# Rescheduling of the background adaLN modulation work inside the second layer's FFN up-projection

A Trainium2 kernel in Tile, reviewed for correctness before it was run.

## The reference

~~~python
import numpy as np
import jax, jax.numpy as jnp
from jax import lax
D_MODEL = 1024
BATCH = 1
SEQ = 512
DEPTH = 2
GRID_W = 64
CTX_LEN = 256
EPS = 1e-6
NA_HEADS = 8
NA_HEAD_DIM = 64
NA_WIDTH = NA_HEADS * NA_HEAD_DIM
NA_KH = 8
NA_KW = 16
HG_HEADS = 4
HG_KEY_DIM = 128
HG_VAL_DIM = 128
HG_KEY = HG_HEADS * HG_KEY_DIM
HG_VAL = HG_HEADS * HG_VAL_DIM
HG_CHUNK = 32
D_FF = 2816
CONV_W = 3
N_EVEN = (DEPTH + 1) // 2
N_ODD = DEPTH // 2
EV_SIZES = [NA_WIDTH, NA_WIDTH, NA_WIDTH, HG_KEY, HG_KEY, HG_KEY, HG_VAL, HG_VAL]
EV_IN = sum(EV_SIZES)
EV_SPLITS = [int(s) for s in np.cumsum(EV_SIZES)[:-1]]
EV_MIX = NA_WIDTH + HG_VAL
kernel_name = "hybrid_na_hgrn2_shortconv_dit_block"
def rms_norm(x, w):
    xf = x.astype(jnp.float32)
    y = xf * lax.rsqrt(jnp.mean(xf * xf, axis=-1, keepdims=True) + EPS)
    return (y * w.astype(jnp.float32)).astype(x.dtype)
def modulate(h, shift, scale):
    return h * (1.0 + scale[:, None, :]) + shift[:, None, :]
def dwconv3(h, w, b):
    hp = jnp.pad(h, ((0, 0), (1, 1), (0, 0)))
    return hp[:, :-2] * w[0] + hp[:, 1:-1] * w[1] + hp[:, 2:] * w[2] + b
def neighbourhood_attention(q, k, v, k_ctx, v_ctx, rpb):
    b, s, h, d = q.shape
    rows = s // GRID_W
    kh = min(NA_KH, rows)
    kw = NA_KW
    scale = d ** -0.5
    cols = np.arange(GRID_W)
    col_start = np.clip(cols - kw // 2, 0, GRID_W - kw)
    col_idx = col_start[:, None] + np.arange(kw)[None, :]
    col_rel = col_idx - cols[:, None] + (NA_KW - 1)
    rpb_c = rpb.astype(jnp.float32)[:, :, col_rel]
    qg = q.reshape(b, rows, GRID_W, h, d)
    kg = k.reshape(b, rows, GRID_W, h, d)
    vg = v.reshape(b, rows, GRID_W, h, d)
    def row_block(args):
        r, q_row = args
        r0 = jnp.clip(r - kh // 2, 0, rows - kh)
        k_rows = lax.dynamic_slice_in_dim(kg, r0, kh, axis=1)
        v_rows = lax.dynamic_slice_in_dim(vg, r0, kh, axis=1)
        k_nb = k_rows[:, :, col_idx]
        v_nb = v_rows[:, :, col_idx]
        row_rel = r0 + jnp.arange(kh) - r + (NA_KH - 1)
        bias = rpb_c[:, row_rel].transpose(0, 2, 1, 3)
        s_loc = jnp.einsum('bqhd,brqwhd->bhqrw', q_row, k_nb).astype(jnp.float32) * scale + bias[None]
        s_ctx = jnp.einsum('bqhd,bkhd->bhqk', q_row, k_ctx).astype(jnp.float32) * scale
        logits = jnp.concatenate([s_loc.reshape(b, h, GRID_W, kh * kw), s_ctx], axis=-1)
        p = jax.nn.softmax(logits, axis=-1).astype(v.dtype)
        p_loc = p[..., :kh * kw].reshape(b, h, GRID_W, kh, kw)
        p_ctx = p[..., kh * kw:]
        return (jnp.einsum('bhqrw,brqwhd->bqhd', p_loc, v_nb)
                + jnp.einsum('bhqk,bkhd->bqhd', p_ctx, v_ctx))
    out = lax.map(row_block, (jnp.arange(rows), qg.transpose(1, 0, 2, 3, 4)))
    return out.transpose(1, 0, 2, 3, 4).reshape(b, s, h, d)
def context_attention(q, k, v):
    s = jnp.einsum('bqhd,bkhd->bhqk', q, k).astype(jnp.float32) * (q.shape[-1] ** -0.5)
    p = jax.nn.softmax(s, axis=-1).astype(v.dtype)
    return jnp.einsum('bhqk,bkhd->bqhd', p, v)
def hgrn2_scan(q, k, v, log_f, s0):
    b, h, l, _ = q.shape
    n = l // HG_CHUNK
    def to_chunks(t):
        return t.reshape(b, h, n, HG_CHUNK, t.shape[-1]).transpose(2, 0, 1, 3, 4)
    causal_in_chunk = jnp.tril(jnp.ones((HG_CHUNK, HG_CHUNK), dtype=bool))
    def step(state, inp):
        qc, kc, vc, gc = inp
        bcum = jnp.cumsum(gc, axis=2)
        btot = bcum[:, :, -1:]
        qe = qc * jnp.exp(bcum)
        ke = kc * jnp.exp(-bcum)
        att = jnp.where(causal_in_chunk, jnp.einsum('bhtk,bhsk->bhts', qe, ke), 0.0)
        o = jnp.einsum('bhtk,bhkv->bhtv', qe, state) + jnp.einsum('bhts,bhsv->bhtv', att, vc)
        kd = kc * jnp.exp(btot - bcum)
        new_state = jnp.exp(btot)[:, :, 0, :, None] * state + jnp.einsum('bhsk,bhsv->bhkv', kd, vc)
        return new_state, o
    s_end, o = lax.scan(step, s0, (to_chunks(q), to_chunks(k), to_chunks(v), to_chunks(log_f)))
    return o.transpose(1, 2, 0, 3, 4).reshape(b, h, l, v.shape[-1]), s_end
def hgrn2_final_state(k, v, log_f):
    bcum = jnp.cumsum(log_f, axis=2)
    return jnp.einsum('bhtk,bhtv->bhkv', k * jnp.exp(bcum[:, :, -1:] - bcum), v)
def _heads(a, dh):
    b, l, _ = a.shape
    return a.astype(jnp.float32).reshape(b, l, -1, dh).transpose(0, 2, 1, 3)
def _hg_gates(f_pres, i, lb):
    v = _heads(i, HG_VAL_DIM)
    dirs = []
    for d, f_pre in enumerate(f_pres):
        lbd = lb[d].astype(jnp.float32).reshape(HG_HEADS, 1, HG_KEY_DIM)
        fg = lbd + (1.0 - lbd) * jax.nn.sigmoid(_heads(f_pre, HG_KEY_DIM))
        dirs.append((1.0 - fg, jnp.log(fg)))
    return v, dirs
def _hg_readout(o, g, norm_w):
    b, _, l, _ = o.shape
    o = o * lax.rsqrt(jnp.mean(o * o, axis=-1, keepdims=True) + EPS)
    o = o * norm_w.astype(jnp.float32).reshape(HG_HEADS, 1, HG_VAL_DIM)
    o = o.transpose(0, 2, 1, 3).reshape(b, l, HG_VAL)
    return (o * jax.nn.silu(g.astype(jnp.float32))).astype(g.dtype)
def hgrn2_mixer(q, fs, i, g, cq, cfs, ci, cg, lb, norm_w, with_ctx_out):
    v, dirs = _hg_gates(fs, i, lb)
    vc, dirs_c = _hg_gates(cfs, ci, lb)
    qh = jax.nn.silu(_heads(q, HG_KEY_DIM))
    if with_ctx_out:
        cqh = jax.nn.silu(_heads(cq, HG_KEY_DIM))
    b = q.shape[0]
    zero_state = jnp.zeros((b, HG_HEADS, HG_KEY_DIM, HG_VAL_DIM), jnp.float32)
    o_lat = jnp.zeros_like(qh[..., :HG_VAL_DIM])
    o_ctx = None
    for d in range(2):
        tr = (lambda a: jnp.flip(a, axis=2)) if d == 1 else (lambda a: a)
        k, lf = dirs[d]
        kc, lfc = dirs_c[d]
        if with_ctx_out:
            oc, s_ctx = hgrn2_scan(tr(cqh), tr(kc), tr(vc), tr(lfc), zero_state)
            o_ctx = tr(oc) if o_ctx is None else o_ctx + tr(oc)
        else:
            s_ctx = hgrn2_final_state(tr(kc), tr(vc), tr(lfc))
        ol, _ = hgrn2_scan(tr(qh), tr(k), tr(v), tr(lf), s_ctx)
        o_lat = o_lat + tr(ol)
    y = _hg_readout(o_lat, g, norm_w)
    y_ctx = _hg_readout(o_ctx, cg, norm_w) if with_ctx_out else None
    return y, y_ctx
def even_mixer(h, h_ctx, w_in, w_out, rpb, lb, hg_norm_w, with_ctx_out):
    b, s, _ = h.shape
    na_q, na_k, na_v, hg_q, hg_ff, hg_fb, hg_i, hg_g = jnp.split(h @ w_in, EV_SPLITS, axis=-1)
    cna_q, cna_k, cna_v, chg_q, chg_ff, chg_fb, chg_i, chg_g = jnp.split(h_ctx @ w_in, EV_SPLITS, axis=-1)
    def nh(a):
        return a.reshape(a.shape[0], a.shape[1], NA_HEADS, NA_HEAD_DIM)
    a_lat = neighbourhood_attention(nh(na_q), nh(na_k), nh(na_v), nh(cna_k), nh(cna_v), rpb)
    g_lat, g_ctx = hgrn2_mixer(hg_q, (hg_ff, hg_fb), hg_i, hg_g,
                               chg_q, (chg_ff, chg_fb), chg_i, chg_g, lb, hg_norm_w, with_ctx_out)
    y = jnp.concatenate([a_lat.reshape(b, s, NA_WIDTH), g_lat], axis=-1) @ w_out
    y_ctx = None
    if with_ctx_out:
        a_ctx = context_attention(nh(cna_q), nh(cna_k), nh(cna_v))
        y_ctx = jnp.concatenate([a_ctx.reshape(b, h_ctx.shape[1], NA_WIDTH), g_ctx], axis=-1) @ w_out
    return y, y_ctx
def short_conv_mixer(h, w_in, conv_w, conv_b, w_out):
    gate_b, gate_c, u = jnp.split(h @ w_in, 3, axis=-1)
    return (gate_b * dwconv3(gate_c * u, conv_w, conv_b)) @ w_out
def conv_ffn(h, w_up, conv_w, conv_b, w_down):
    a, val = jnp.split(h @ w_up, 2, axis=-1)
    return (jax.nn.gelu(dwconv3(a, conv_w, conv_b), approximate=False) * val) @ w_down
def setup_inputs(seed: int = 0) -> dict:
    key = jax.random.key(seed)
    ks = jax.random.split(key, 24)
    f32 = jnp.float32
    nrm = lambda k, shape, s: jax.random.normal(k, shape, f32) * s
    D = D_MODEL
    return {
        "x": nrm(ks[0], (BATCH, SEQ, D), 1.0),
        "c": nrm(ks[1], (BATCH, D), 1.0),
        "ctx": nrm(ks[2], (BATCH, CTX_LEN, D), 1.0),
        "c_ctx": nrm(ks[3], (D,), 1.0),
        "ada_w": nrm(ks[4], (DEPTH, D, 6 * D), 0.5 * D ** -0.5),
        "ada_b": nrm(ks[5], (DEPTH, 6 * D), 0.02),
        "norm_mix_w": 1.0 + nrm(ks[6], (DEPTH, D), 0.02),
        "norm_ffn_w": 1.0 + nrm(ks[7], (DEPTH, D), 0.02),
        "ev_w_in": nrm(ks[8], (N_EVEN, D, EV_IN), D ** -0.5),
        "ev_w_out": nrm(ks[9], (N_EVEN, EV_MIX, D), EV_MIX ** -0.5),
        "na_rpb": nrm(ks[10], (N_EVEN, NA_HEADS, 2 * NA_KH - 1, 2 * NA_KW - 1), 0.1),
        "hg_lb_logits": nrm(ks[11], (N_EVEN + 1, 2, HG_KEY), 0.1),
        "hg_norm_w": 1.0 + nrm(ks[12], (N_EVEN, HG_VAL), 0.02),
        "od_w_in": nrm(ks[13], (N_ODD, D, 3 * D), D ** -0.5),
        "od_conv_w": nrm(ks[14], (N_ODD, CONV_W, D), CONV_W ** -0.5),
        "od_conv_b": nrm(ks[15], (N_ODD, D), 0.02),
        "od_w_out": nrm(ks[16], (N_ODD, D, D), D ** -0.5),
        "ffn_w_up": nrm(ks[17], (DEPTH, D, 2 * D_FF), D ** -0.5),
        "ffn_conv_w": nrm(ks[18], (DEPTH, CONV_W, D_FF), CONV_W ** -0.5),
        "ffn_conv_b": nrm(ks[19], (DEPTH, D_FF), 0.02),
        "ffn_w_down": nrm(ks[20], (DEPTH, D_FF, D), D_FF ** -0.5),
        "final_norm_w": 1.0 + nrm(ks[21], (D,), 0.02),
    }
def reference(x, c, ctx, c_ctx, ada_w, ada_b, norm_mix_w, norm_ffn_w, ev_w_in, ev_w_out,
              na_rpb, hg_lb_logits, hg_norm_w, od_w_in, od_conv_w, od_conv_b, od_w_out,
              ffn_w_up, ffn_conv_w, ffn_conv_b, ffn_w_down, final_norm_w):
    lb_all = jnp.cumsum(jax.nn.softmax(hg_lb_logits.astype(jnp.float32), axis=0), axis=0)[:N_EVEN]
    silu_c = jax.nn.silu(c)
    silu_cc = jax.nn.silu(c_ctx)[None]
    xc = ctx
    for layer in range(DEPTH):
        j = layer // 2
        is_even = layer % 2 == 0
        ctx_feeds_later = any(l % 2 == 0 for l in range(layer + 1, DEPTH))
        mod = silu_c @ ada_w[layer] + ada_b[layer]
        shift_m, scale_m, gate_m, shift_f, scale_f, gate_f = jnp.split(mod, 6, axis=-1)
        if is_even or ctx_feeds_later:
            mod_c = silu_cc @ ada_w[layer] + ada_b[layer]
            cshift_m, cscale_m, cgate_m, cshift_f, cscale_f, cgate_f = jnp.split(mod_c, 6, axis=-1)
            h_ctx = modulate(rms_norm(xc, norm_mix_w[layer]), cshift_m, cscale_m)
        h = modulate(rms_norm(x, norm_mix_w[layer]), shift_m, scale_m)
        if is_even:
            y, y_ctx = even_mixer(h, h_ctx, ev_w_in[j], ev_w_out[j], na_rpb[j], lb_all[j],
                                  hg_norm_w[j], ctx_feeds_later)
        else:
            y = short_conv_mixer(h, od_w_in[j], od_conv_w[j], od_conv_b[j], od_w_out[j])
            y_ctx = (short_conv_mixer(h_ctx, od_w_in[j], od_conv_w[j], od_conv_b[j], od_w_out[j])
                     if ctx_feeds_later else None)
        x = x + gate_m[:, None, :] * y
        h = modulate(rms_norm(x, norm_ffn_w[layer]), shift_f, scale_f)
        x = x + gate_f[:, None, :] * conv_ffn(h, ffn_w_up[layer], ffn_conv_w[layer],
                                              ffn_conv_b[layer], ffn_w_down[layer])
        if ctx_feeds_later:
            xc = xc + cgate_m[:, None, :] * y_ctx
            hc = modulate(rms_norm(xc, norm_ffn_w[layer]), cshift_f, cscale_f)
            xc = xc + cgate_f[:, None, :] * conv_ffn(hc, ffn_w_up[layer], ffn_conv_w[layer],
                                                     ffn_conv_b[layer], ffn_w_down[layer])
    return rms_norm(x, final_norm_w)
_drawn_inputs = setup_inputs
def setup_inputs(seed=0):
    import zlib
    import numpy as np
    out = dict(_drawn_inputs(seed))
    spreads = {}
    factors = {'ctx': 2.713,
     'norm_mix_w': 4.603,
     'norm_ffn_w': 5.914,
     'na_rpb': 8.0,
     'hg_lb_logits': 8.0,
     'hg_norm_w': 8.0,
     'od_conv_b': 64.0,
     'ffn_conv_b': 8.0,
     'final_norm_w': 7.726}
    for name, (base, spread) in spreads.items():
        noise = np.random.default_rng([zlib.crc32(name.encode()), seed]).standard_normal(out[name].shape)
        drawn = base * np.exp(spread * noise) if base else spread * noise
        out[name] = __import__('jax').numpy.asarray(drawn.astype(out[name].dtype))
    for name, factor in factors.items():
        out[name] = (out[name] * factor).astype(out[name].dtype)
    return out
~~~

## The kernel before

This version read memory that it had not written, or went out of bounds:

~~~text
RuntimeError: Attempt to read data for sbuf tensor mod_77 (id: 11) accessed memory that's uninitialized
~~~

Parts that the change does not touch are left out, as marked.

~~~python
from contextlib import ExitStack
import numpy as np
import concourse.bass as bass
import concourse.tile as tile
from concourse import mybir
from concourse._compat import with_exitstack
F32 = mybir.dt.float32
F32R = mybir.dt.float32r
BF16 = mybir.dt.bfloat16
I32 = mybir.dt.int32
AF = mybir.ActivationFunctionType
ALU = mybir.AluOpType
AX = mybir.AxisListType
PSUM = bass.MemoryType.PSUM
P = 128
D = 1024
KT = D // P
T = 512
TC = 256
FF = 2816
FT = FF // P
EPS = 1e-6
NEG = -1e30
WPAD = 47
# ... lines 25 to 28 left out
class Weights:
# ... lines 30 to 40 left out
    def _load(self):
        raw = self.pool.tile([P, 2048], F32, tag="wraw", name=f"wraw{self.nload}", bufs=2)
# ... lines 43 to 51 left out
    def conv(self):
# ... lines 53 to 63 left out
        if self.spare:
            pool, th, tl = self.spare.pop(0)
            hi = pool.tile([P, 1024], F32R, tag=th, name=f"whi{self.nsub}")
            lo = pool.tile([P, 1024], F32R, tag=tl, name=f"wlo{self.nsub}")
        else:
            hi = self.pool.tile([P, 1024], F32R, tag="whi", name=f"whi{self.nsub}", bufs=3)
            lo = self.pool.tile([P, 1024], F32R, tag="wlo", name=f"wlo{self.nsub}", bufs=3)
# ... lines 71 to 77 left out
    HOME = {"A11": ("a", 0), "S1": ("a", 1), "A12": ("b", 0), "W1": ("c", None), "S2": ("d", 0), "S4": ("d", 1),
            "S3": ("e", 0), "A22": ("e", 1), "W2": ("f", None)}
    def _block(self, c, nm):
        V = self.nc.vector
        quarters = self.raw[c][0]
        A21, A22, A11, A12 = (quarters[:, 0, 512 * i : 512 * i + 512] for i in range(4))
        if nm == "S1":
            s3 = self.pool.tile([P, 512], F32, tag="ws3", name=f"ws3{self.nsub}", bufs=1)
# ... lines 86 to 98 left out
        if z in (None, 0):
            self.half[key] = [self.pool.tile([P, 1024], F32R, tag=t, name=f"{t}{self.nsub}", bufs=3) for t in ("whi", "wlo")]
# ... lines 101 to 114 left out
class Weave:
# ... lines 116 to 133 left out
    def drain(self, until=None):
        while self.tasks and not (until and until()):
            self.t = max(self.t, min(t[0] for t in self.tasks) - 1)
            self.tick()
@with_exitstack
def backbone(ctx: ExitStack, tc: tile.TileContext, a, out, dump=None):
    nc = tc.nc
    V, S, G, TE = nc.vector, nc.scalar, nc.gpsimd, nc.tensor
    def dbg(name, ap):
        if dump is not None and name in dump:
            nc.sync.dma_start(dump[name], ap)
    x, ctxt = a["xT"], a["ctxT"]
# ... lines 146 to 149 left out
    cp = ctx.enter_context(tc.tile_pool(name="cp", bufs=1))
    wp = ctx.enter_context(tc.tile_pool(name="wp", bufs=2))
    ap_ = ctx.enter_context(tc.tile_pool(name="ap_", bufs=1))
    zp = ctx.enter_context(tc.tile_pool(name="zp", bufs=1))
    yp = ctx.enter_context(tc.tile_pool(name="yp", bufs=1))
# ... lines 155 to 192 left out
    cst = cp.tile([P, 769], F32, name="cst")
    ident, sel = cst[:, 0:128], cst[:, 128:256]
    smask = cst[:, 256:769]
    hgm = cp.tile([P, 256], I32, name="hgm")
    ones = cp.tile([P, P], F32, name="ones")
    epsc = cp.tile([P, 1], F32, name="epsc")
    V.memset(ones[:], 1.0)
    V.memset(epsc[:], EPS)
    vec = cp.tile([P, 372], F32, name="vec")
    pv, abT, fcv = vec[:, 0:100], vec[:, 100:196], (vec[:, 196:284], vec[:, 284:372])
    mod = cp.tile([P, 3, 48], F32, name="mod")
    sil = cp.tile([P, 8, 32], F32, name="sil")
    oml = cp.tile([P, 8], F32, name="oml")
    noml = cp.tile([P, 8], F32, name="noml")
    amul = cp.tile([P, 5, KT], F32, name="amul")
    rowv = lambda i, n: pv[:, i : i + n]
    m1 = ExitStack()
    mp = m1.enter_context(tc.tile_pool(name="mp", bufs=1))
    y0 = [yp.tile([P, 2, T], F32R, tag=f"y{k}", name=f"h0_{k}") for k in range(KT)]
    h0 = [(t[:, 0], t[:, 1]) for t in y0]
    hc4 = [mp.tile([P, 4, TC], F32R, tag="hc", name=f"hc{i}", bufs=4) for i in range(4)]
    hch = lambda k: hc4[k // 4][:, k % 4]
    hcl = lambda k: hc4[2 + k // 4][:, k % 4]
    qf = [mp.tile([P, T], F32, tag=f"qh{i}", name=f"qh{i}", bufs=1)[:] for i in range(4)]
# ... lines 217 to 219 left out
    def gate(h, src):
        t = zp.tile([P, T], F32, tag=f"z{4 + h}", name=f"gg{h}")
# ... lines 222 to 231 left out
    def rms(srcs, n, nm, pool, aux):
        acc = pool.tile([P, n], F32, tag="sqa" + nm, name="sqa" + nm, bufs=1)
        for k in range(KT):
# ... lines 235 to 237 left out
            sq = pool.tile([P, n], F32, tag="sq" + nm, name=f"sq{nm}{k}", bufs=4)
# ... lines 239 to 247 left out
    def modulated(hi, lo, u, c, k):
        A, B = amul[:, c, k : k + 1], mod[:, 2 * c, k : k + 1]
# ... lines 250 to 253 left out
    kvp = mx.enter_context(tc.tile_pool(name="kvp", bufs=1, reuse_waits="tile"))
# ... lines 255 to 263 left out
    with ExitStack() as st:
        sp = st.enter_context(tc.tile_pool(name="sp", bufs=1))
        sa = st.enter_context(tc.tile_pool(name="sa", bufs=1, space=PSUM))
        aux_t = lambda nm: sa.tile([P, T], F32, tag="aux", name=nm, bufs=2)
        xs = [zp.tile([P, T], F32, tag=f"z{k}", name=f"xs{k}") for k in range(KT)]
# ... lines 269 to 274 left out
        def fetch(k):
            if k >= KT:
                return
            raw = wp.tile([P, 2048], F32, tag="wraw", name=f"araw{k}", bufs=2)
# ... lines 279 to 283 left out
            wr = sp.tile([P, 768], F32, tag="w0r", name=f"w0r{k}", bufs=3)
# ... lines 285 to 290 left out
        sg = sp.tile([P, 16], F32, name="sg")
# ... lines 292 to 296 left out
        wb = sp.tile([P, KT], F32, name="wb")
# ... lines 298 to 301 left out
        def ada_tile(k, then=None):
# ... lines 303 to 307 left out
            row = sp.tile([P, 256], F32, tag="row", name=f"row{k}", bufs=2)
# ... lines 309 to 318 left out
        def conv(k):
            if k >= KT:
                return
            wh = sp.tile([P, 768], F32R, tag="w0h", name=f"w0h{k}", bufs=2)
            wl = sp.tile([P, 768], F32R, tag="w0l", name=f"w0l{k}", bufs=2)
# ... lines 324 to 326 left out
        acc = sp.tile([P, T], F32, name="sqax")
        R = sp.tile([P, T], F32, name="rx")
        pr = aux_t("prx")
        for k in range(KT):
            sq = acc if k == 0 else sp.tile([P, T], F32, tag="sqx", name=f"sqx{k}", bufs=4)
# ... lines 332 to 342 left out
        ct = [sp.tile([P, D], F32, name=f"ct{i}") for i in range(2)]
        ctx_task = context()
        pq = [sa.tile([P, T], F32, name=f"pq{i}") for i in range(6)]
        for k in range(KT):
# ... lines 347 to 358 left out
            for m in range(6):
                ms = slice(m * P, (m + 1) * P)
                mm3(pq[m][:], wh[:, ms], wl[:, ms], h0[k][0], h0[k][1], k == 0, k == KT - 1)
                if k > 6 or (k == 6 and m % 2):
                    next(ctx_task, None)
                if k == KT - 1 and m in (2, 4):
                    ws.conv()
        lb = sp.tile([P, 24], F32, name="lb")
# ... lines 367 to 376 left out
        for m in range(4):
            sg = sp.tile([P, T], F32, tag="sgq", name=f"sgq{m}", bufs=2)
# ... lines 379 to 390 left out
    class Ada:
        jobs = [(0, p_, j) for p_ in range(2, 6) for j in range(2)] + [(1, p_, j) for p_ in range(6) for j in range(2)]
        n, calls, raw, late = 0, 0, {}, []
        def load(self):
# ... lines 395 to 397 left out
            raw = ap_.tile([P, T], F32, tag="araw", name=f"ar{n}", bufs=2)
            nc.sync.dma_start(raw[:], ada_w[l][r * P : (r + 1) * P, p_ * D + j * T : p_ * D + (j + 1) * T])
            self.raw[n] = raw
        def unit(self, aux):
            self.calls += 1
            while self.late and self.late[0][0] <= self.calls:
                self.late.pop(0)[1]()
            if self.n >= 8 * len(self.jobs):
# ... lines 406 to 412 left out
            if r == 0:
                self.acc = ap_.tile([P, T], F32, tag="aacc", name=f"aa{self.n}", bufs=1)
# ... lines 415 to 419 left out
            red = ap_.tile([P, 16], F32, tag="ared", name=f"ad{self.n}", bufs=1)
# ... lines 421 to 439 left out
    pa = mx.enter_context(tc.tile_pool(name="pa", bufs=3, space=PSUM, reuse_waits="tile"))
    px = mx.enter_context(tc.tile_pool(name="px", bufs=5, space=PSUM, reuse_waits="tile"))
    acc_t = lambda nm: pa.tile([P, T], F32, tag="acc", name=nm, bufs=3)
    aux_t = lambda nm: px.tile([P, T], F32, tag="aux", name=nm, bufs=5)
    hg = ExitStack()
    hp = hg.enter_context(tc.tile_pool(name="hp", bufs=1, reuse_waits="tile"))
    vh = [zp.tile([P, T], F32, tag=f"z{i}", name=f"vh{i}") for i in range(4)]
    vhc = hp.tile([P, 2, T], F32, name="vhc")
    att = [hp.tile([P, T], F32, name=f"att{i}") for i in range(2)]
# ... lines 449 to 464 left out
    for j in range(2):
# ... lines 466 to 468 left out
        for s, i in [(s, i) for i0 in ((0, 4), (4, 6)) for s in range(2) for i in range(*i0)]:
# ... lines 470 to 472 left out
            for k in range(4 * s, 4 * s + 4):
                wh, wl = w[s]
                hh, hl = (lat if i < 4 else ctxs)(k)
                ts = slice((i % 4) * P, (i % 4) * P + P)
                first, last = k == 0 and i % 2 == 0, k == KT - 1
                TE.matmul(o, hh[:, ts], wh[:, k % 4], start=first, stop=False, skip_group_check=True)
                TE.matmul(o, hl[:, ts], wh[:, k % 4], start=False, stop=False, skip_group_check=True)
# ... lines 480 to 487 left out
    def direction(h, d, s, sc):
# ... lines 489 to 494 left out
        fc = hp.tile([P, TC + 2], F32, tag="fc", name=f"fc{nm}", bufs=1)
        G.memset(fc[:, 0 : TC + 2 : TC + 1], 1.0)
        S.activation(fc[:, 1 : TC + 1], sc[:], AF.Identity, scale=nom, bias=1.0)
        rc = hp.tile([P, TC], F32, tag="rc", name=f"rc{nm}", bufs=1)
# ... lines 499 to 505 left out
        fg = hp.tile([P, T + 2], F32, tag="fg", name=f"fg{nm}", bufs=1)
        G.memset(fg[:, 0 : T + 2 : T + 1], 1.0)
        S.activation(fg[:, 1 : T + 1], s[:], AF.Identity, scale=nom, bias=1.0)
        qn_ = hp.tile([P, T], F32, tag="qn", name=f"qn{nm}", bufs=3)
        kn_ = hp.tile([P, T], F32, tag="kn", name=f"kn{nm}", bufs=3)
# ... lines 511 to 520 left out
        kct = hp.tile([P, TC], F32, tag="ckt", name=f"ckt{nm}", bufs=1)
        S.copy(kct[:], pk[:, 0:TC])
        tot = 31 if fwd else 0
        tb = hp.tile([P, 18], F32, tag="tb", name=f"tb{nm}", bufs=2)
        G.memset(tb[:, 0:18:17], 1.0)
        V.tensor_copy(tb[:, 1:17], qn_[:, tot::32])
        cv = hp.tile([P, 4, 16], F32, tag="cv", name=f"cv{nm}", bufs=2)
# ... lines 528 to 531 left out
        et = hp.tile([P, 4], F32, tag="et", name=f"et{nm}", bufs=2)
        V.tensor_tensor(et[:], cv[:, 0, 3::4], tb[:, 4:17:4], ALU.mult)
        def full(eng, nm_, src, z, bufs):
            r = hp.tile([P, T], F32, tag=nm_, name=nm_ + nm, bufs=bufs)
            eng.tensor_tensor(v32(r[:]), v32(src[:]), rep(cv[:, z, :, None], 32), ALU.mult)
            return r
        def halves(eng, nm_, src, late):
            r = hp.tile([P, 4, 64], F32, tag=nm_, name=nm_ + nm, bufs=3)
# ... lines 540 to 550 left out
        st = hp.tile([P, 4, P], F32, tag="st", name=f"st{nm}", bufs=3)
        S.copy(st[:, order[0]], ps[:, 0:P])
        ke = hp.tile([P, T], F32, tag="ke", name=f"ke{nm}", bufs=3)
# ... lines 554 to 560 left out
        kt = hp.tile([P, 3 * P], F32, tag="kt", name=f"kt{nm}", bufs=1)
# ... lines 562 to 577 left out
    def head(h):
# ... lines 579 to 582 left out
        def scores(half):
# ... lines 584 to 608 left out
            am[half] = hp.tile([P, 2, P], F32, tag="as", name=f"as{h}{half}", bufs=2)
            a4 = a_[:].rearrange("p (n d c) -> p n d c", n=2, d=2)
            V.tensor_tensor(am[half][:], a4[:, :, 0], a4[:, :, 1], ALU.add)
        def outputs(half):
            for nn in range(2):
                n = 2 * half + nn
                o = po[:, n * P : (n + 1) * P]
                for d, (qn_, kn_, ke, qi, qb, kb, st) in enumerate(hd):
                    TE.matmul(o, st[:, n], qi[:, n * P : (n + 1) * P], start=n == 0 and d == 0, stop=False,
                              skip_group_check=True)
                TE.matmul(o, vh[n][:, hs], am[half][:, nn], start=False, stop=True, skip_group_check=True)
# ... lines 620 to 626 left out
        sq = hp.tile([P, T], F32, tag="fg", name=f"osq{h}", bufs=1)
# ... lines 628 to 637 left out
    for h in range(4):
        for d in range(2):
# ... lines 640 to 642 left out
            s = hp.tile([P, T], F32, tag="s", name=f"s{h}{d}", bufs=2)
# ... lines 644 to 646 left out
            sc = hp.tile([P, TC], F32, tag="sc", name=f"sc{h}{d}", bufs=2)
# ... lines 648 to 655 left out
    def key_value(p_):
        for c in "kv":
# ... lines 658 to 660 left out
            t = kvp.tile([P, T + TC], F32, tag=c, name=f"{c}T{p_}")
# ... lines 662 to 667 left out
    def query(m):
# ... lines 669 to 671 left out
        qn[m] = mp.tile([P, T], F32, tag=f"qn{m}", name=f"qn{m}")
# ... lines 673 to 679 left out
    np_ = nas.enter_context(tc.tile_pool(name="np_", bufs=1, reuse_waits="tile"))
    namt = np_.tile([P, 768], F32, name="nam")
# ... lines 682 to 684 left out
    def attention():
        pair, todo = {}, []
        def bias(p_):
            rb = np_.tile([P, 8, 2, 32], F32, tag="rb", name=f"rb{p_}", bufs=1)
# ... lines 689 to 693 left out
            for e in range(2):
                b_ = np_.tile([P, 3, 256], F32, tag="bm", name=f"bm{p_}{e}", bufs=4)
# ... lines 696 to 701 left out
        def begin(p_):
            KS = np_.tile([P, 2, T + TC], F32R, tag="KS", name=f"KS{p_}", bufs=2)
            QS = np_.tile([P, 2, 2, T], F32R, tag="QS", name=f"QS{p_}", bufs=2)
            kl = np_.tile([P, T + TC], F32R, tag="kl", name=f"kl{p_}", bufs=1)
# ... lines 706 to 716 left out
            vn = np_.tile([P, 6, P], F32, tag="vn", name=f"vn{p_}", bufs=1)
# ... lines 718 to 730 left out
        def score(p_, b, e):
# ... lines 732 to 739 left out
            sm = np_.tile([P, 4], F32, tag="sm", name=f"sm{nm}", bufs=6)
# ... lines 741 to 743 left out
            pe = np_.tile([P, T], F32, tag="pe", name=f"pe{nm}", bufs=3)
# ... lines 745 to 748 left out
        def turn(p_, b, e, pe):
# ... lines 750 to 752 left out
            pT = np_.tile([P, T], F32, tag="pT", name=f"pT{p_}{b}{e}", bufs=2)
            S.copy(pT[:], pt[:])
            return pT
        def values(p_, b, pT):
# ... lines 757 to 762 left out
            if b == 3:
                hi = zp.tile([P, T], F32R, tag=f"z{p_}", name=f"mnh{p_}")[:]
                lo = mp.tile([P, T], F32R, tag=f"qn{p_}", name=f"mnl{p_}")[:]
# ... lines 766 to 792 left out
    def gated():
        for h in range(4):
# ... lines 795 to 798 left out
            hi = mp.tile([P, T], F32R, tag=f"qh{h}", name=f"mgh{h}", bufs=1)[:]
            if h == 0:
                lo = mp.tile([P, T], F32R, name="mgl0")[:]
            else:
                lo = zp.tile([P, T], F32R, tag=f"z{3 + h}", name=f"mgl{h}")[:]
# ... lines 804 to 830 left out
    xp = ctx.enter_context(tc.tile_pool(name="xp", bufs=1, side="right", reuse_waits="tile"))
    xT = [xp.tile([P, T], F32, name=f"xT{k}") for k in range(KT)]
    for k in range(KT):
        nc.sync.dma_start(xT[k][:], x[k * P : (k + 1) * P, :])
    fp = ctx.enter_context(tc.tile_pool(name="fp", bufs=1, side="right", reuse_waits="tile"))
    gq = ctx.enter_context(tc.tile_pool(name="gq", bufs=1, side="right", reuse_waits="tile"))
    HALF = (slice(0, TC), slice(TC, T))
    def mms(o, w, src, base, k0, k1, c, first, last):
        wh, wl = w
        for k in range(k0, k1):
            hh, hl = src[k]
            mm3(o[:, c], wh[:, k - base], wl[:, k - base], hh[:, c], hl[:, c], first and k == base, last and k == k1 - 1)
    class Norm:
        def __init__(self, nm, ai, bcol):
            self.nm, self.ai, self.bcol = nm, ai, bcol
            self.acc = fp.tile([P, T], F32, tag="sqa", name=f"sqa{nm}", bufs=1)
            self.r = fp.tile([P, T], F32, tag="r", name=f"r{nm}", bufs=1)
            self.pr = {}
            self.h = []
            for k in range(KT):
                t = yp.tile([P, 2, T], F32R, tag=f"y{k}", name=f"h{nm}{k}")
                self.h.append((t[:, 0], t[:, 1]))
        def back(self, o, m, c, gate):
# ... lines 854 to 857 left out
            self.sq = fp.tile([P, T], F32, tag="t", name=f"sq{self.nm}{m}{c.start}", bufs=5)
# ... lines 859 to 867 left out
        def outs(self, c):
            u = {}
            for k in range(KT + 2):
                if k < KT:
                    A, B = amul[:, self.ai, k : k + 1], mod[:, self.bcol[0], self.bcol[1] + k : self.bcol[1] + k + 1]
                    u[k] = fp.tile([P, T], F32, tag="t", name=f"u{self.nm}{k}{c.start}", bufs=5), B
                    pin(V.scalar_tensor_tensor(u[k][0][:, c], xT[k][:, c], A, self.r[:, c], ALU.mult, ALU.mult))
                    S.activation(self.h[k][0][:, c], u[k][0][:, c], AF.Identity, bias=B)
                if k > 1:
                    hh, hl = self.h[k - 2]
                    t, B = u[k - 2]
                    pin(V.scalar_tensor_tensor(hl[:, c], t[:, c], B, hh[:, c].bitcast(F32), ALU.add, ALU.subtract))
                yield
    def project_back(nm, src, groups, gate, norm, start=0):
        A, B = HALF
        steps = [(m, g_) for m in range(start, 4) for g_ in range(len(groups))]
        for n, (mp_, gi) in enumerate(steps):
            k0, k1 = groups[gi]
            if gi == 0:
                o = [acc_t(f"pb{nm}{mp_}{i}") for i in range(2)]
            w = [ws.get(), ws.get()]
            first, lastg = gi == 0, gi == len(groups) - 1
            if n == len(steps) - 1:
                break
            if n == len(steps) - 2:
                ws.spare = [(gq, f"q{2 * i}", f"q{2 * i + 1}") for i in range(3)]
                ws.ahead(4)
            if n < len(steps) - 2 or len(groups) > 1:
                units(4 if len(groups) == 1 else 5)
            for i in range(2):
                mms(o[i], w[i], src, k0, k0, k1, slice(0, T), first, lastg)
                if lastg:
                    norm.back(o[i], 2 * mp_ + i, slice(0, T), gate)
                    if mp_ or i:
                        norm.add(slice(0, T))
        cut = (k0 + 3 * k1) // 4
        ws.ahead(4)
        mms(o[0], w[0], src, k0, k0, k1, A, first, True)
        norm.back(o[0], 6, A, gate)
        norm.add(A)
        log_exp_table()
        mms(o[1], w[1], src, k0, k0, k1, A, first, True)
        norm.back(o[1], 7, A, gate)
        norm.add(A)
        mms(o[0], w[0], src, k0, k0, cut, B, False, False)
        norm.total(A)
        norm.scale(A)
        mms(o[0], w[0], src, k0, cut, k1, B, False, True)
        mms(o[1], w[1], src, k0, k0, k1, B, False, True)
        norm.back(o[0], 6, B, gate)
        oa = norm.outs(A)
        for _ in range(4):
            next(oa)
        norm.add(B)
        norm.back(o[1], 7, B, gate)
        next(oa)
        next(oa)
        norm.add(B)
        for _ in oa:
            pass
        def rest():
            norm.total(B)
            norm.scale(B)
            for _ in norm.outs(B):
                pass
        return rest
    def pair(nm, src):
        w = [ws.get(), ws.get()]
        o = [acc_t(f"pp{nm}{i}") for i in range(2)]
        for i in range(2):
            mms(o[i], w[i], src, 0, 0, KT, slice(0, T), True, True)
        return o
    def quad(nm, src, rest):
        w = [ws.get(0) for _ in range(4)]
        o = [acc_t(f"pp{nm}{i}") for i in range(4)]
        for c in HALF:
            for k in range(KT):
                for i in range(4):
                    hh, hl = src[k]
                    mm3(o[i][:, c], w[i][0][:, k], w[i][1][:, k], hh[:, c], hl[:, c], k == 0 and c.start == 0,
                        k == KT - 1)
                if c.start == 0 and k == 3:
                    rest()
        ws.pin = pin
        ws.ahead(2)
        ws.pin = lambda i: i
        return o[:2], o[2:]
    def differences(l, src):
        A, B = HALF
        h = []
        for k in range(4):
            t = gp.tile([P, T], F32, tag=f"g{k}", name=f"hs{l}{k}")
            V.tensor_tensor(t[:], src[k][0].bitcast(F32), src[k][1].bitcast(F32), ALU.add)
            h.append(t)
        d = [gp.tile([P, 2, TC], F32, tag=f"g{4 + i}", name=f"df{l}{i}") for i in range(4)]
        r = [None] + [fp.tile([P, 2, 2, TC], F32R, tag=f"T{i}", name=f"T{l}{i}") for i in (2, 3, 4)]
        for z in range(2):
            V.tensor_tensor(d[0][:, z], h[z][:, B], h[z][:, A], ALU.subtract)
        for i in (1, 2, 3):
            for z in range(2):
                m = h[2 + z][:, A if i == 3 else B]
                n = {1: d[0][:, z], 2: h[z][:, B], 3: d[1][:, z]}[i]
                V.tensor_tensor(d[i][:, z], m, n, ALU.subtract)
            split(r[i][:, 0], r[i][:, 1], d[i][:])
        for z in range(2):
            split(src[z][0][:, B], src[z][1][:, B], d[0][:, z])
        quarter = lambda k0, c: lambda z: (src[k0 + z][0][:, c], src[k0 + z][1][:, c])
        mv = {f"T{i + 1}": (lambda t: lambda z: (t[:, 0, z], t[:, 1, z]))(r[i]) for i in (1, 2, 3)}
        mv.update({"T1": quarter(0, B), "B11": quarter(0, A), "B21": quarter(2, A), "B22": quarter(2, B),
                   "XA": quarter(4, A), "XB": quarter(4, B)})
        return mv
    def group(nm, mv):
        bank = {n: acc_t(f"p{n}{nm}") for n in "bcad"}
        v = {n: t[:].rearrange("p (g t) -> p g t", g=2) for n, t in bank.items()}
        R = [[fp.tile([P, T], F32, tag=t, name=f"R{nm}{t}", bufs=1) for t in ("sqa", "Rv")],
             [fp.tile([P, T], F32, tag=t, name=f"R{nm}{t}", bufs=1) for t in ("r", "Rw")]]
        base = ws.ncall
        order = ["A11", "S1", "A12", "W1", "S2", "S4", "S3", "A22", "W2"]
        w = {}
        A, B = HALF
        def product(n, wn, xn, first=False, last=False):
            while wn not in w:
                w[order[len(w)]] = ws.get(0)
            wh, wl = w[wn]
            nk = wh.shape[2]
            for g_ in range(2):
                for k in range(nk):
                    mh, ml = mv[xn](k)
                    mm3(v[n][:, g_], wh[:, g_, k], wl[:, g_, k], mh, ml, first and g_ == 0 and k == 0,
                        last and k == nk - 1)
        def upto(n):
            ws.ahead(base + n - ws.ncall)
        def add(n, m, c):
            for g_ in range(2):
                r = R[m][g_][:, c]
                V.tensor_tensor(r, v[n][:, g_], r, ALU.add)
        def copy(n, m, c):
            for g_ in range(2):
                S.copy(R[m][g_][:, c], v[n][:, g_])
        upto(4)
        product("b", "A11", "B11", True)
        product("c", "S1", "T1", True)
        copy("b", 0, A)
        upto(5)
        product("a", "A12", "B21", True)
        copy("c", 1, B)
        upto(7)
        product("a", "W1", "XA", False, True)
        upto(8)
        product("c", "W1", "XB")
        add("a", 0, A)
        product("b", "S2", "T2")
        upto(9)
        product("c", "S4", "B22", False, True)
        copy("b", 0, B)
        product("b", "S3", "T3")
        add("c", 0, B)
        yield R[0]
        upto(11)
        add("b", 1, B)
        product("b", "A22", "T4")
        upto(12)
        product("b", "W2", "XA", False, True)
        product("d", "W2", "XB", True, True)
        copy("b", 1, A)
        add("d", 1, B)
        yield R[1]
    def conv3(t, src, w0, w1, w2, b):
        S.activation(t[:], src, AF.Identity, scale=w1, bias=b)
        V.scalar_tensor_tensor(t[:, 1:], src[:, : T - 1], w0, t[:, 1:], ALU.mult, ALU.add)
        V.scalar_tensor_tensor(t[:, : T - 1], src[:, 1:], w2, t[:, : T - 1], ALU.mult, ALU.add)
    def gtiles(l, f):
        if f < 6:
            t = gq.tile([P, 2, T], F32R, tag=f"q{f}", name=f"g{l}{f}")
            return t[:, 0], t[:, 1]
        pool, tag, at = (zp, "z", 2 * f - 12) if f < 10 else (gp, "g", 2 * f - 20)
        return [pool.tile([P, T], F32R, tag=f"{tag}{at + n}", name=f"g{l}{f}{n}")[:] for n in range(2)]
    def units(n):
        for _ in range(n):
            ada.unit(aux_t)
    def ffn_up(l, src, rest):
        g = []
        mv = []
        def gated_tile(f, oa, ov):
            col = lambda n: fcv[l][:, n : n + 1]
            tt = fp.tile([P, T], F32, tag="t", name=f"cv{l}{f}", bufs=5)
            conv3(tt, oa, col(f), col(22 + f), col(44 + f), col(66 + f))
            S.activation(tt[:], tt[:], AF.Gelu)
            gh, gl = gtiles(l, f)
            V.tensor_tensor(ov[:], ov[:], tt[:], ALU.mult)
            split(gh, gl, ov[:])
            g.append((gh, gl))
        def before():
            rest()
            mv.append(differences(l, src))
        oa, ov = quad(f"a{l}", src, before)
        for i in range(2):
            gated_tile(i, oa[i], ov[i])
        for j in range(1, FT // 2):
            for i, (ra, rv) in enumerate(group(f"{l}{j}", mv[0])):
                gated_tile(2 * j + i, ra, rv)
            if l and 2 < j < 8:
                units(1)
        return g
    mix = [mixn[p_] for p_ in range(4)] + [mixg[h] for h in range(4)]
    nrm = Norm("f0", 2, (0, 24))
    for i in range(2):
        nrm.back(o_first[i], i, slice(0, T), mod[:, 0, 16:24])
        if i:
            nrm.add(slice(0, T))
    mx.close()
    pf = ctx.enter_context(tc.tile_pool(name="pf", bufs=1, space=PSUM, reuse_waits="tile"))
    acc_t = lambda nm: pf.tile([P, T], F32, tag="acc", name=nm, bufs=6)
    aux_t = lambda nm: pf.tile([P, T], F32, tag="aux", name=nm, bufs=2)
    rest = project_back("o0", mix, [(0, 8)], mod[:, 0, 16:24], nrm, 1)
    m1.close()
    gp = ctx.enter_context(tc.tile_pool(name="gp", bufs=1, reuse_waits="tile"))
    for k in range(KT):
        dbg(f"xa{k}", xT[k][:])
    g = ffn_up(0, nrm.h, rest)
    nrm = Norm("m1", 3, (1, 0))
    rest = project_back("d0", g, kgroups, mod[:, 0, 40:48], nrm)
    for k in range(KT):
        dbg(f"xb{k}", xT[k][:])
    mix = []
    for j in range(4):
        if j == 0:
            oc, ou = quad("c", nrm.h, rest)
        else:
            oc = pair(f"c{j}", nrm.h)
            units(3)
        cs = []
        for i in range(2):
            t = gp.tile([P, T], F32, tag=f"g{16 + i}", name=f"cs{j}{i}")
            S.copy(t[:], oc[i][:])
            cs.append(t)
        if j:
            ou = pair(f"u{j}", nrm.h)
            units(3)
        ts_ = []
        for i in range(2):
            m = 2 * j + i
            V.tensor_tensor(cs[i][:], ou[i][:], cs[i][:], ALU.mult)
            t = fp.tile([P, T], F32, tag="t", name=f"sc{m}", bufs=5)
            conv3(t, cs[i], rowv(76 + m, 1), rowv(84 + m, 1), rowv(92 + m, 1), rowv(68 + m, 1))
            ts_.append(t)
        ob = pair(f"b{j}", nrm.h)
        units(3)
        for i in range(2):
            m = 2 * j + i
            mh = gp.tile([P, T], F32R, tag=f"g{2 * m}", name=f"mch{m}")
            ml = gp.tile([P, T], F32R, tag=f"g{2 * m + 1}", name=f"mcl{m}")
            V.tensor_tensor(ob[i][:], ob[i][:], ts_[i][:], ALU.mult)
            split(mh[:], ml[:], ob[i][:])
            mix.append((mh, ml))
    nrm = Norm("f1", 4, (1, 24))
    rest = project_back("o1", mix, [(0, 8)], mod[:, 1, 16:24], nrm)
    for k in range(KT):
        dbg(f"xc{k}", xT[k][:])
    g = ffn_up(1, nrm.h, rest)
    fw = yp.tile([P, D], F32, tag="y4", name="fw")
    fsrc = a["final_norm_w"]
    nc.sync.dma_start(fw[:], bass.AP(fsrc.tensor, fsrc.offset, [[0, P], [1, D]]))
    gb = yp.tile([P, D], F32, tag="y5", name="gb")
    for k2 in range(2):
        pt = aux_t(f"pgb{k2}")
        for k in range(4):
            dg = fp.tile([P, P], F32, tag="dg", name=f"dgb{k2}{k}", bufs=1)
            V.tensor_scalar(dg[:], ident, mod[:, 1, 40 + 4 * k2 + k : 41 + 4 * k2 + k], None, ALU.mult)
            TE.matmul(pt[:, k * P : (k + 1) * P], ones[:], dg[:], start=True, stop=True, skip_group_check=True)
        S.copy(gb[:, k2 * T : (k2 + 1) * T], pt[:])
    xk = [yp.tile([P, D], F32, tag=f"y{i}", name=f"xk{i}") for i in range(4)]
    for i in range(4):
        for k2 in range(2):
            pt = aux_t(f"pxk{i}{k2}")
            for k in range(4):
                TE.transpose(pt[:, k * P : (k + 1) * P], xT[4 * k2 + k][:, i * P : (i + 1) * P], ident)
            S.copy(xk[i][:, k2 * T : (k2 + 1) * T], pt[:])
    ss = fp.tile([P, 4, 8], F32, tag="ss", name="ssf")
    def down(o, w, i, k0):
        ts = slice(i * P, (i + 1) * P)
        for k in range(k0, min(k0 + 4, FT)):
            gh, gl = g[k]
            TE.matmul(o[i][:, 0:256], gh[:, ts], w[0][:, k - k0], start=k == 0, stop=False)
            TE.matmul(o[i][:, 0:256], gl[:, ts], w[0][:, k - k0], start=False, stop=False)
            TE.matmul(o[i][:, 0:256], gh[:, ts], w[1][:, k - k0], start=False, stop=k == FT - 1)
    def residual(o, i, j):
        js = slice(j * 256, (j + 1) * 256)
        t = fp.tile([P, 256], F32, tag="t", name=f"yt{j}{i}", bufs=5)
        V.tensor_tensor(t[:], o[i][:, 0:256], gb[:, js], ALU.mult)
        V.tensor_tensor(xk[i][:, js], xk[i][:, js], t[:], ALU.add)
        S.activation(t[:], xk[i][:, js], AF.Square, accum_out=ss[:, i, j : j + 1])
    subs = range(0, FT, 4)
    for j in range(4):
        o = [acc_t(f"pd1{j}{i}") for i in range(4)]
        for k0 in subs if j < 3 else subs[:-2]:
            w = ws.get()
            for i in range(4):
                down(o, w, i, k0)
        if j < 3:
            for i in range(4):
                residual(o, i, j)
    for i in range(4):
        V.tensor_tensor(xk[i][:, 0:768], xk[i][:, 0:768], fw[:, 0:768], ALU.mult)
        V.tensor_reduce(ss[:, i, 4:5], ss[:, i, 0:3], axis=AX.X, op=ALU.add)
        V.tensor_scalar(ss[:, i, 4:5], ss[:, i, 4:5], 1.0 / D, EPS, ALU.mult, ALU.add)
    w = [ws.get(), ws.get()]
    log_exp_table()
    for i in range(4):
        for b in range(2):
            down(o, w[b], i, subs[b - 2])
        residual(o, i, 3)
        S.activation(ss[:, i, 5:6], ss[:, i, 3:4], AF.Ln, scale=1.0 / D, bias=ss[:, i, 4:5])
        S.activation(ss[:, i, 5:6], ss[:, i, 5:6], AF.Exp, scale=-0.5)
        r = ss[:, i, 5:6]
        V.scalar_tensor_tensor(xk[i][:, 768:], xk[i][:, 768:], r, fw[:, 768:], ALU.mult, ALU.mult)
        S.activation(xk[i][:, 0:512], xk[i][:, 0:512], AF.Copy, scale=r)
        V.tensor_scalar(xk[i][:, 512:768], xk[i][:, 512:768], r, None, ALU.mult)
        nc.scalar.dma_start(out[0, i * P : (i + 1) * P, 0:512], xk[i][:, 0:512])
        nc.sync.dma_start(out[0, i * P : (i + 1) * P, 512:], xk[i][:, 512:])
_INS = ["ada_w", "ev_w_in", "ev_w_out", "od_w_in", "od_w_out", "ffn_w_up", "ffn_w_down", "final_norm_w"]
def layout(inputs):
    arrays = {n: np.ascontiguousarray(inputs[n]) for n in _INS}
    arrays["xT"] = np.ascontiguousarray(np.asarray(inputs["x"])[0].T)
    arrays["ctxT"] = np.ascontiguousarray(np.asarray(inputs["ctx"])[0].T)
    vecs = [inputs[n] for n in ("c", "c_ctx", "norm_mix_w", "norm_ffn_w", "hg_norm_w", "hg_lb_logits", "od_conv_b",
                                "od_conv_w", "ada_b")]
    for l in range(2):
        vecs += [inputs["ffn_conv_w"][l], inputs["ffn_conv_b"][l]]
    q = np.asarray(inputs["ffn_w_up"]).reshape(2, KT, P, 2, FT // 2, 2, P)[:, :, :, :, 1:]
    blk = lambda k0, k1, m: q[:, k0:k1, :, :, :, m].transpose(0, 4, 2, 3, 1, 5).reshape(2, FT // 2 - 1, P, -1)
    arrays["upq"] = np.ascontiguousarray(np.stack([
        np.concatenate([blk(0, 2, 1), blk(2, 4, 1), blk(0, 2, 0), blk(2, 4, 0)], -1),
        np.concatenate([blk(4, 8, 0), blk(4, 8, 1)], -1)], 2))
    arrays["vec"] = np.ascontiguousarray(np.concatenate([np.asarray(v).reshape(-1, P) for v in vecs], 0).T)
    rpb = np.asarray(inputs["na_rpb"])[0].reshape(4, 2, 15, 31)
    rp = np.zeros((4, 15, 2, WPAD), rpb.dtype)
    rp[:, :, :, 8:39] = rpb.transpose(0, 2, 1, 3)
    arrays["rpb"] = rp
    i = np.arange(P)
    arrays["cst"] = np.concatenate([np.eye(P), i[:, None] % 32 == i[None, :] % 32,
                                    np.broadcast_to(np.arange(513) % 32 == 0, (P, 513))], 1).astype(np.float32)
    j = np.arange(32)
    c0 = 15 - i % 16
    m = np.zeros((3, P, 2, 8, 16), np.float32)
    for n, lo in enumerate((np.maximum(c0, 8), c0, np.minimum(c0, 8))):
        ok = (j[None, :] >= lo[:, None]) & (j[None, :] < lo[:, None] + 16)
        m[n] = np.where(ok, 0.0, -NEG).reshape(P, 2, 1, 16)
    arrays["nam"] = np.ascontiguousarray(m.reshape(3, P, 256).transpose(1, 0, 2).reshape(P, 768))
    arrays["hgm"] = np.concatenate([i[:, None] <= i[None, :], i[:, None] >= i[None, :]], 1).astype(np.int32)
    return arrays
def kernel(**inputs):
    import concourse.bacc as _bacc
    from concourse.bass_utils import run_bass_kernel_spmd as _run
    nc = _bacc.Bacc("TRN2", target_bir_lowering=False, num_devices=1, dynamic_dma_scratch_size=1024)
    arrays = {f"in_{n}_dram": v for n, v in layout(inputs).items()}
    aps = {n[3:-5]: nc.dram_tensor(n, v.shape, mybir.dt.from_np(v.dtype), kind="ExternalInput").ap()
           for n, v in arrays.items()}
    out = nc.dram_tensor("out_0_dram", (1, T, D), F32, kind="ExternalOutput").ap()
    with tile.TileContext(nc) as tc:
        backbone(tc, aps, out)
    r = _run(nc, [arrays], core_ids=[0])
    return r.results[0]["out_0_dram"]
~~~

## The change

The modulation vectors for both layers are computed in small background units, interleaved with matmul phases so that their weight DMAs and vector work hide behind TensorE. The change gives the second layer's FFN up-projection a larger share of this work: two units after each of its first eight group steps, in place of one unit after five of them. The remaining layer-1 modulation columns, which the final residual gate uses, should then be finished before the last down-projection sets up its gate.

~~~diff
--- before.py
+++ after.py
@@ -1065,10 +1065,10 @@
             gated_tile(i, oa[i], ov[i])
         for j in range(1, FT // 2):
             for i, (ra, rv) in enumerate(group(f"{l}{j}", mv[0])):
                 gated_tile(2 * j + i, ra, rv)
-            if l and 2 < j < 8:
-                units(1)
+            if l and j < 9:
+                units(2)
         return g
     mix = [mixn[p_] for p_ in range(4)] + [mixg[h] for h in range(4)]
     nrm = Norm("f0", 2, (0, 24))
     for i in range(2):
~~~

## The check

The check is the build for the chip, then a run in the instruction-level simulator with its race detector on. The run must end, and the outputs must be finite and agree with the reference within bounds. The ways it can end:

A. it passes
B. a data race: two accesses to the same memory (SBUF, PSUM or DRAM) that nothing orders, a PSUM bank conflict among them
C. a semaphore race: a wait that different increments can meet, or an increment or clear that is not ordered with a wait and can change what the wait sees
D. deadlock or hang: instructions wait on each other for ever, whether the build finds the cycle, the simulator stops, or the run times out
E. NaN or inf turns up in an output or on the way
F. wrong values: finite, but they differ from the reference by more than the check allows
G. a read of memory that was never written or still holds another tile's data, or an access out of bounds
H. the build refuses the kernel: no space, an operand or instruction that the hardware rules do not allow, or a check of the builder such as low-precision accumulation
I. the chip stops the program with an error

## The review, before the run

**What was missing.** The earlier run stopped on a read of unwritten bytes in `mod`. `mod` is filled by `Ada.unit`, and the work is fixed. `jobs` holds 4·2 entries for layer 0 and 6·2 for layer 1, so 20 jobs. The guard `self.n >= 8 * len(self.jobs)` makes that 160 units. Finished jobs also go through `self.late`, whose entries fire at a later call count. The last job therefore needs some further calls, d. No visible line flushes the queue at the end, so only the number of calls decides.

**Counting calls.** Let E be the calls made in the hidden part, up to the first output projection.
- `project_back("o0", …, 1)` has 3 steps. Only n=0 satisfies `n < len(steps) - 2`, which gives 4.
- `ffn_up(0)` gives 0.
- `project_back("d0")`: 22 k-tiles in weight tiles of 8 imply three groups, so 12 steps. The last one breaks first, leaving 11·5 = 55.
- The short conv gives 3 for j=0 (only after `ob`) and 9 for each of j=1..3, so 30.
- `project_back("o1")` runs units at n=0 and n=1, so 8.
- `ffn_up(1)` gave 5 before (j=3..7). It now gives 16 (j=1..8, two each).

The total goes from E+102 to E+113, and the need is 160+d.

**Every consumer, with the same E.**
- The `f0` outputs need jobs through p_=4 of layer 0: 48+d ≤ E+4, so E ≥ 44+d.
- The first `back` of d0 needs p_=5: 64+d ≤ E+19, so E ≥ 45+d.
- The `m1` outputs need 96+d ≤ E+59, so E ≥ 37+d.
- The o1 gate needs 112+d ≤ E+93, so E ≥ 19+d.
- The `f1` outputs need 144+d ≤ E+97, so E ≥ 47+d.
- The final gate `mod[:, 1, 40 + 4 * k2 + k : …]` needs E ≥ 58+d before the change and E ≥ 47+d after it.

The final gate was the tightest consumer. It now needs exactly what `f1` already needs: the 16 new calls match the 16 units of the last two jobs. If the earlier run got through `f1` and failed at `dgb`, the shortage was at most 11 and the change covers it. If the shortage was already present at `f1`, this edit comes too late and the same error returns. The hidden E cannot be read, so this is the place that deserves the least trust.

**Program order of the writes.** The units run inside `ffn_up(1, …)`. The reads in the `dgb` loop come after it, so Tile sees write then read on `mod` and orders them. Surplus calls stop at the guard.

**PSUM.** `pf` has 6 `acc` and 2 `aux` tiles of [128, 512] fp32, one bank each, which fills the eight banks the Trainium skill's PSUM page gives. The units draw only on `aux`. The group holds four `acc` tiles. `rest()` has run by then, so the norm sums no longer compete for `aux`. The same use occurred at j=3..7.

**SBUF slots.** `araw` (2), `aacc` (1) and `ared` (1) live in `ap_`, and no matmul group touches them. Four or five units in a row are already issued in `project_back`, so two in a row adds no new slot pattern.

**Queues.** `araw` loads share `nc.sync` with other loads. A wait for an `araw` slot depends only on earlier VectorE reads of the tile, so no cycle is visible.

**Pins.** `ws.pin` is reset to the identity at the end of `quad`, before the groups.

**Semaphores.** Tile generates all of them; the change adds none by hand.

**Numerics.** Each modulation column is computed by the same code, only earlier or later. The gate, conv and Strassen-style products are unchanged.

**Chances.** A 77%, B 2%, C 1%, D 3%, E 1%, F 4%, G 10%, H 2%, I 0%.

Forecast: A.

## The result

The version gave wrong values.

~~~text
output 0 (1, 512, 1024): relative error 1.997e-01 (under 2e-2 is asked for); farthest at (0, 400, 136): -48.87889862060547 for -27.49556541442871
~~~

## The repair

A later version passed the same check. Against the failing version:

~~~diff
--- before.py
+++ after.py
@@ -963,25 +963,26 @@
         r = [None] + [fp.tile([P, 2, 2, TC], F32R, tag=f"T{i}", name=f"T{l}{i}") for i in (2, 3, 4)]
         for z in range(2):
             V.tensor_tensor(d[0][:, z], h[z][:, B], h[z][:, A], ALU.subtract)
         for i in (1, 2, 3):
             for z in range(2):
                 m = h[2 + z][:, A if i == 3 else B]
                 n = {1: d[0][:, z], 2: h[z][:, B], 3: d[1][:, z]}[i]
                 V.tensor_tensor(d[i][:, z], m, n, ALU.subtract)
             split(r[i][:, 0], r[i][:, 1], d[i][:])
-        for z in range(2):
-            split(src[z][0][:, B], src[z][1][:, B], d[0][:, z])
         quarter = lambda k0, c: lambda z: (src[k0 + z][0][:, c], src[k0 + z][1][:, c])
         mv = {f"T{i + 1}": (lambda t: lambda z: (t[:, 0, z], t[:, 1, z]))(r[i]) for i in (1, 2, 3)}
         mv.update({"T1": quarter(0, B), "B11": quarter(0, A), "B21": quarter(2, A), "B22": quarter(2, B),
                    "XA": quarter(4, A), "XB": quarter(4, B)})
-        return mv
+        def first():
+            for z in range(2):
+                split(src[z][0][:, B], src[z][1][:, B], d[0][:, z])
+        return mv, first
     def group(nm, mv):
         bank = {n: acc_t(f"p{n}{nm}") for n in "bcad"}
         v = {n: t[:].rearrange("p (g t) -> p g t", g=2) for n, t in bank.items()}
         R = [[fp.tile([P, T], F32, tag=t, name=f"R{nm}{t}", bufs=1) for t in ("sqa", "Rv")],
              [fp.tile([P, T], F32, tag=t, name=f"R{nm}{t}", bufs=1) for t in ("r", "Rw")]]
         base = ws.ncall
         order = ["A11", "S1", "A12", "W1", "S2", "S4", "S3", "A22", "W2"]
         w = {}
         A, B = HALF
@@ -1053,20 +1054,21 @@
             tt = fp.tile([P, T], F32, tag="t", name=f"cv{l}{f}", bufs=5)
             conv3(tt, oa, col(f), col(22 + f), col(44 + f), col(66 + f))
             S.activation(tt[:], tt[:], AF.Gelu)
             gh, gl = gtiles(l, f)
             V.tensor_tensor(ov[:], ov[:], tt[:], ALU.mult)
             split(gh, gl, ov[:])
             g.append((gh, gl))
         def before():
             rest()
-            mv.append(differences(l, src))
+            mv.extend(differences(l, src))
         oa, ov = quad(f"a{l}", src, before)
+        mv[1]()
         for i in range(2):
             gated_tile(i, oa[i], ov[i])
         for j in range(1, FT // 2):
             for i, (ra, rv) in enumerate(group(f"{l}{j}", mv[0])):
                 gated_tile(2 * j + i, ra, rv)
             if l and j < 9:
                 units(2)
         return g
     mix = [mixn[p_] for p_ in range(4)] + [mixg[h] for h in range(4)]
~~~

## Which parts matter

Each of these was run through the same check:

- only the part of the repair at lines 972 to 973 (from `for z in range(2):`) of the failing version: gave wrong values ("output 0 (1, 512, 1024): relative error 7.084e-01 (under 2e-2 is asked for); farthest at (0, 445, 136): 48.071998596191406 for -52.30219268798828")
- the repair without its part at lines 972 to 973 (from `for z in range(2):`) of the failing version: gave wrong values, as before

## Why

The fault is not in the changed lines. It is in how `quad` and `differences` share the tiles `src[0]` and `src[1]`, in code that was already present before the change. The earlier run stopped at the unwritten bytes of `mod`, before its output could be compared. This version got past that read, so the unit counts now suffice, and the comparison exposed the older error.

`ffn_up` passes `before` to `quad` as its `rest` argument. `quad` runs `for c in HALF` outermost and `k` inside it. It calls the callback at `if c.start == 0 and k == 3:`, in the middle of the first token half. All reads of the second half, `hh[:, c]` and `hl[:, c]` with c = 256..511, come later in code order.

`before` first runs `rest()`, which writes the second half of the normalised input. It then runs `differences`, whose last write is:

`split(src[z][0][:, B], src[z][1][:, B], d[0][:, z])`

For z = 0 and 1 this replaces h_z[B] by h_z[B] − h_z[A], stored as hi and lo parts. That value is T1, a difference of the activation operand in the Strassen-style scheme, kept in place of a quarter the groups no longer need. `quad` still needs that quarter. Its second pass over `k` reads the tiles after the overwrite and accumulates:

Σ_{k≥2} W_kᵀ h_k[B] + Σ_{k=0,1} W_kᵀ (h_k[B] − h_k[A])

Each of its four accumulators, two gate tiles and two value tiles, is therefore off by −Σ_{k=0,1} W_kᵀ h_k[A] at every token from 256 up. At token 400 the k = 0 and 1 products of token 144 are subtracted. Gated tiles f = 0 and 1 of the 22 are wrong there, in both layers. All values stay finite and the accesses are ordered by their code order, so nothing but the comparison objects. The farthest element, (0, 400, 136), lies in the second half as expected.

The repair has two parts that work together:
- It deletes the early `split` at lines 972 to 973.
- It puts the same `split` into `first()`, returned next to `mv` and called as `mv[1]()` after `oa, ov = quad(...)`. `return mv, first` and `mv.extend` only carry it there.

The write now follows every read in `quad` and still precedes the first use of T1, `product("c", "S1", "T1", True)` in `group`. Its source `d[0]` is still intact: its tag `g4` is next taken by `gtiles` at f = 12.

The part runs decide this. With only the deletion, `quarter(0, B)` gives plain h[B] where the groups expect T1. Bank `c`, which feeds half B of both result pairs, is then wrong in all ten groups, 20 of the 22 tiles. That run gave 7.084e-01, with its farthest element again in the second half, at token 445. With the repair minus the deletion, the early overwrite remains and the deferred one only repeats it; that run failed as before. So the write must move, and neither removing it nor adding a later copy is enough. The repair cures the arithmetic.

`if l and j < 9:` and `units(2)` are kept unchanged by the repair and have nothing to do with the wrong values. How the 1.997e-01 divides between the two layers is not shown.

## On a chip

The chip would very probably give the same wrong values. The overwrite precedes the second-half reads in the code's own order and the generated waits keep that order, so TensorE would multiply the differences there too. This rests on the code; no chip run is shown.

## The review in hindsight

The step that went wrong is "The gate, conv and Strassen-style products are unchanged." That they were unchanged is true, but the review took it to mean that they were right. The only earlier run shown had died on a `mod` read, so no shown run had compared this kernel's output with the reference.

The review also wrote "`rest()` has run by then", so it had the callback's place before the groups in view. It used that only to ask about `aux` banks, not about what the callback writes.

Three printed places would have shown the fault:
- `quad` calls its callback at `c.start == 0 and k == 3`, with the whole B pass still to come.
- `before` calls `differences` there.
- `differences` ends by splitting `d[0]` into `src[z][..][:, B]`, the same tiles that `quad` reads as `src[k]` for k = 0 and 1.

Listing the readers of `src[0][:, B]` after that write would have turned up the second pass of `quad`.

The counting of units was sound as far as the run shows: the read of unwritten `mod` did not return. The weight on G went to a question that the change had settled.

## What to carry to other kernels

When a change only removes an early stop such as an uninitialised read, code that no run has yet compared with the reference needs review as if it were new. Where a callback runs in the middle of a loop nest, list every tile it overwrites and check whether later trips of the enclosing loops still read the old contents. An operand stored in place over its source may be written only after the source's last reader and before the operand's first use. Ordered accesses give no race report, so a clean race detector says nothing about such a mistake; here it was the output comparison that showed it.
